# A change to a kernel

A Trainium2 kernel in raw Bass. Each change is traced through the code before it is run; then its result is given, and at the end why.

## The inputs

From the reference program:

~~~python
D_MODEL = 1024
BATCH = 1
SEQ = 1024
DEPTH = 1
DEC_BATCH = 8
DEC_SEQ = 16
PAST_LEN = 1024
CHUNK = 64
D_MIX = D_MODEL
D_ATTN = D_MIX // 2
D_POOL = D_MIX - D_ATTN
HEAD_DIM = 64
N_Q_HEADS = D_ATTN // HEAD_DIM
N_KV_HEADS = 2
Q_PER_KV = N_Q_HEADS // N_KV_HEADS
D_KV = N_KV_HEADS * HEAD_DIM
WINDOW = 128
WIN_CHUNKS = WINDOW // CHUNK
ROPE_THETA = 10000.0
POOL_WINDOWS = (2, 4, 8, 16)
N_POOL_GROUPS = len(POOL_WINDOWS)
POOL_GROUP = D_POOL // N_POOL_GROUPS
POOL_HIST = max(POOL_WINDOWS) - 1
D_IN = D_ATTN + 2 * D_KV + D_ATTN + D_POOL + D_POOL
LN_EPS = 1e-5
DN_ALPHA = (2 * DEPTH) ** 0.25
DN_BETA = (8 * DEPTH) ** -0.25
NEG_INF = -1e30
kernel_name = "hybrid_swa_sink_pool_streaming_step"
_drawn_inputs = setup_inputs
def setup_inputs(seed: int = 0) -> dict:
    key = jax.random.key(seed)
    ks = jax.random.split(key, 16)
    f32 = jnp.float32
    rows = min(WINDOW, PAST_LEN)
    nrm = lambda k, s, sc: jax.random.normal(k, s, f32) * sc
    w_in = nrm(ks[7], (DEPTH, D_MODEL, D_IN), D_MODEL ** -0.5)
    v0 = D_ATTN + D_KV
    w_in = w_in.at[:, :, v0:v0 + D_KV].multiply(DN_BETA)
    return {
        "x_prompt": nrm(ks[0], (BATCH, SEQ, D_MODEL), 1.0),
        "x_sample": nrm(ks[1], (DEC_BATCH, DEC_SEQ, D_MODEL), 1.0),
        "cache_k": nrm(ks[2], (DEPTH, DEC_BATCH, rows, N_KV_HEADS, HEAD_DIM), 1.0),
        "cache_v": nrm(ks[3], (DEPTH, DEC_BATCH, rows, N_KV_HEADS, HEAD_DIM), DN_BETA),
        "state_pool": nrm(ks[4], (DEPTH, DEC_BATCH, POOL_HIST, D_POOL), 1.0),
        "c_prompt": nrm(ks[5], (BATCH, D_MODEL), 1.0),
        "c_sample": nrm(ks[6], (DEC_BATCH, D_MODEL), 1.0),
        "w_ada": nrm(ks[8], (DEPTH, D_MODEL, 3 * D_MODEL), 0.5 * D_MODEL ** -0.5),
        "b_ada": nrm(ks[9], (DEPTH, 3 * D_MODEL), 0.02),
        "w_in": w_in,
        "attn_sinks": nrm(ks[10], (DEPTH, N_Q_HEADS), 0.5),
        "w_pool": nrm(ks[11], (DEPTH, N_POOL_GROUPS, POOL_GROUP, POOL_GROUP), POOL_GROUP ** -0.5),
        "pool_scale": 1.0 + nrm(ks[12], (DEPTH, D_POOL), 0.1),
        "w_out": nrm(ks[13], (DEPTH, D_MIX, D_MODEL), DN_BETA * D_MIX ** -0.5),
        "ln_g": 1.0 + nrm(ks[14], (DEPTH, D_MODEL), 0.05),
        "ln_b": nrm(ks[15], (DEPTH, D_MODEL), 0.02),
    }
def setup_inputs(seed=0):
    import zlib
    import numpy as np
    out = dict(_drawn_inputs(seed))
    spreads = {}
    factors = {'state_pool': 5.01, 'attn_sinks': 8.0, 'pool_scale': 8.0, 'ln_b': 2.869}
    for name, (base, spread) in spreads.items():
        noise = np.random.default_rng([zlib.crc32(name.encode()), seed]).standard_normal(out[name].shape)
        drawn = base * np.exp(spread * noise) if base else spread * noise
        out[name] = __import__('jax').numpy.asarray(drawn.astype(out[name].dtype))
    for name, factor in factors.items():
        out[name] = (out[name] * factor).astype(out[name].dtype)
    return out
~~~

## The kernel

This version passes the check below. Parts that the changes do not touch are left out, as marked.

~~~python
import concourse.bass as bass
from concourse import mybir
import itertools
import numpy as np
F32 = mybir.dt.float32
F32R = mybir.dt.float32r
ALU = mybir.AluOpType
ACT = mybir.ActivationFunctionType
AX = mybir.AxisListType
P = 128
D = 1024
SEQ = 1024
NSEQ = 8
LS = 16
TOK = SEQ + NSEQ * LS
KT = D // P
TILES = TOK // P
NCH = 3
CW = TOK // NCH
PW2 = SEQ - 2 * CW
HD = 64
QB = 64
NQ = 16
WIN = 128
# ... lines 25 to 29 left out
GROWS = 1 + NSEQ
GQ = GROWS * D // P
# ... lines 32 to 43 left out
HX = 5
# ... lines 45 to 63 left out
UNITS = unit_list()
NU = len(UNITS)
BLOCK_OF = {"k": [K_BLK], "v": [V_BLK], "ga": GA_BLK, "q": Q_BLK, "u": U_BLK, "gp": GP_BLK}
def block_of(n):
    kind, j, _ = UNITS[n]
# ... lines 69 to 91 left out
for n in SLOTS:
    m = n + 1
# ... lines 94 to 109 stand in the diff
    if i >= NQ:
        return WIN, LS
# ... lines 112 to 116 left out
NEW = WIN - QB
OUTPUTS = [(t, 512 * half, 512) for t in range(TILES) for half in range(2)]
OUTPUTS[-1:] = [(TILES - 1, 512, 256), (TILES - 1, 768, 256)]
def wo_low_count(k):
    return k + 1
def seconds(i):
    return sum(keys_of(s)[1] > 0 for s in range(i + 1))
# ... lines 124 to 130 stand in the diff
                y_out, kT_out, vT_out, upT_out, usT_out, kcT_out, vc_out):
    top = [nc.sbuf_base + 31 & ~31]
    def place(name, shape, dt=F32, at=None):
        size = 4
        for s in shape[1:]:
            size *= s
        if at is None:
            at = top[0]
            top[0] = (at + size + 31) & ~31
        return nc.alloc_sbuf_tensor_at(name, shape, dt, offset=at)
    def region(size):
        at = top[0]
# ... lines 143 to 145 left out
    h_hi = place("h_hi", [P, NCH, KT, CW], F32R, at=r_h)
# ... lines 147 to 150 left out
    xs = place("xs", [P, TILES, D], at=r_mx)
# ... lines 152 to 159 left out
    hx = place("hx", [P, HX, CW], at=r_v)
# ... lines 161 to 170 left out
    r_ks = top[0]
    xT = place("xT", [P, len(EARLY), CW], at=r_p)
    assert len(EARLY) * CW * 4 <= r_k - r_p
    Ks = place("Ks", [P, NSP, 2, WIN])
# ... lines 175 to 180 stand in the diff
    sinT = place("sinT", [P, TOK], at=r_u + 4 * CW * 4 + TOK * 4)
    assert 4 * CW * 4 + 2 * TOK * 4 <= 3 * UB * 4
    uext = place("uext", [P, UW], at=r_u)
    sA = place("sA", [P, UW], at=r_u + UB * 4)
    sB = place("sB", [P, UW], at=r_u + 2 * UB * 4)
    gateB = place("gateB", [P, 2, D], at=r_u)
# ... lines 187 to 197 left out
    w_hi = place("w_hi", [P, 2, KT, P], F32R, at=r_hl)
# ... lines 199 to 202 left out
    part = place("part", [P, 2, 512])
    gq = place("gq", [P, 5, GQ], at=r_part)
    PT1b = place("PT1b", [P, 512], at=r_part)
    PT2b = place("PT2b", [P, 256], at=r_part + 512 * 4)
    PT3b = place("PT3b", [P, 256], at=r_part + 768 * 4)
# ... lines 208 to 216 stand in the diff
    s1T = place("s1T", [P, KT, 9])
    psc2 = place("psc2", [P, 4])
# ... lines 219 to 230 left out
    es = place("es", [P, 2, 4])
# ... lines 232 to 238 left out
    proj_ps = nc.alloc_psum_tensor("proj_ps", [P, 3, 512], F32)
    s_ps = nc.alloc_psum_tensor("s_ps", [P, 4, 512], F32)
    t_ps = s_ps[:, 2:4, :]
# ... lines 242 to 248 stand in the diff
    ld_wo = [sem(f"ld_wo{k}") for k in range(KT)]
    ld_kv = [sem(f"ld_kv{i}") for i in range(NSP)]
    ld_hist = sem("ld_hist"); ld_ln = sem("ld_ln")
    ld_xf = [sem(f"ld_xf{i}") for i in range(2)]
    st_y = [sem(f"st_y{i}") for i in range(2)]
# ... lines 254 to 260 stand in the diff
    dve_step = sem("dve_step"); c_done = sem("c_done"); stats_done = sem("stats_done"); mod_done = sem("mod_done")
    hx_done = sem("hx_done"); hlo_v = sem("hlo_v"); dve_free = sem("dve_free"); rope_done = sem("rope_done")
    d_done = sem("d_done"); max_done = sem("max_done"); p_done = sem("p_done"); pt2_done = sem("pt2_done"); mix_done = sem("mix_done")
    vte_done = sem("vte_done"); mlo_v = sem("mlo_v"); mlo_p = sem("mlo_p"); r_done = sem("r_done"); g_done = sem("g_done"); wlo_v = sem("wlo_v"); wlo_e = sem("wlo_e"); consts_v = sem("consts_v")
    pool_step = sem("pool_step"); rstd_done = sem("rstd_done"); wlo_done = sem("wlo_done"); hlo_p = sem("hlo_p"); sum_done = sem("sum_done")
    yb_done = sem("yb_done")
    def keys_sets(i):
        return (PT1, PT2, PT3) if i % 2 == 0 else (PT1b, PT2b, PT3b)
    def cols(c):
        return slice(CW * c, CW * (c + 1))
# ... lines 271 to 273 left out
        return wo_raw[:, (NBLK + k) % RAW, :] if k < RAW else wo_rest[:, k - RAW, :]
    def unit_bank(n):
# ... lines 276 to 287 stand in the diff
        else:
            eng.wait_ge(wlo_done, b + 1 - sum(x < b for x in DVE_LOW))
    block = nc.Block()
    with block as block:
# ... lines 292 to 299 stand in the diff
            def load_w(b):
                if b >= RAW:
# ... lines 302 to 324 left out
            def store_u(s):
                g = GROUPS[s]
                sp.wait_ge(act_free, freed_count(unit_index("u", g, NCH - 1))[1])
# ... lines 328 to 336 stand in the diff
            load_ada(0)
# ... lines 338 to 348 stand in the diff
            load_w(3)
            sp.dma_start(wp[:], w_pool).then_inc(ld_small, 16)
# ... lines 351 to 357 left out
            for g in range(4):
                sp.dma_start(g_parts[g], part[32 * g:32 * g + GROWS, :, :]).then_inc(st_parts, 16)
# ... lines 360 to 428 left out
            sp.wait_ge(st_y[1], 16 * (TILES // 2))
# ... lines 430 to 434 left out
        def _(pe):
            def ada(a, slices=range(KT)):
                if a < 4:
                    w = wada[a]
                else:
                    w = wada_late
                    pe.wait_ge(ld_late, 16 * (a - 3))
                if a == 0:
                    pe.wait_ge(c_done, 1)
                if 1 <= a < 4:
                    pe.wait_ge(ada_evac, a)
                elif a == 4:
                    pe.wait_ge(dve_free, freed_count(SPARE_UNIT)[1])
                elif a == 5:
# ... lines 449 to 456 stand in the diff
                    mm.then_inc(ada_done, 1)
            def select(a):
                pe.wait_ge(ada_evac, a + 1)
# ... lines 460 to 481 stand in the diff
                            i = t - 3 * c
                            mm = pe.transpose(b[:, P * i:P * (i + 1)], xs[:, t, P * k:P * (k + 1)], ident[:])
# ... lines 484 to 490 stand in the diff
                        mm = pe.transpose(early_bank(e)[:, P * t:P * (t + 1)], xs[:, t, P * k:P * (k + 1)], ident[:])
                    mm.then_inc(xe_done, 1)
            def first_products(n, part):
                b, c = block_of(n), n // 2
                if part is w_hi:
# ... lines 496 to 503 stand in the diff
                    pe.wait_ge(hhi_done, hi_count(("p", c, k)))
                    pe.matmul(unit_bank(n)[:, 0:CW], part[:, b % 2, k, :], h_hi[:, c, k, :], start=(part is w_hi and k == 0), stop=False)
# ... lines 506 to 508 left out
                    pe.wait_ge(act_free if act else dve_free, v)
# ... lines 510 to 521 stand in the diff
                for k in slices:
                    if c == 2 and k % 4 == 0:
                        pe.wait_ge(hhi_done, hi_count(("s", 2, k // 4)))
# ... lines 525 to 532 stand in the diff
                w = block_of(n) % 2
                for k in slices:
                    pe.wait_ge(hlo_p, LOW_ORDER.index(("p", c, k)) + 1)
                    if c == 2:
                        pe.wait_ge(hlo_v, k // 4 + 1)
                    mm = pe.matmul(bank[:, 0:CW], w_hi[:, w, k, :], h_lo[:, c, k, :], start=False, stop=(k == KT - 1))
                if slices[-1] == KT - 1:
                    mm.then_inc(unit_done, 1)
# ... lines 541 to 543 left out
            def low_pair(c, a):
                for n in (2 * c, 2 * c + 1):
                    low_products(n, (2 * a, 2 * a + 1))
            def keep_busy(count):
                pe.wait_ge(consts_v, 1)
                for _ in range(count):
                    pe.matmul(proj_ps[:, 2, :], vnew[:, 0, :], vnew[:, 4:8, :].rearrange("p c d -> p (c d)"), start=True, stop=True)
            def bridge(count):
                pe.wait_ge(ada_evac, 1)
                for _ in range(count):
                    pe.matmul(s_ps[:, 1, 0:P], vnew[:, 0, :], vnew[:, 4, :], start=True, stop=True)
            def unit(n):
                kind, j, c = UNITS[n]
                bank = unit_bank(n)
                wait_bank(n)
                if kind == "z":
                    pe.wait_ge(d_done, GROUPS.index(j) + 1)
                    pe.wait_ge(ld_small, 16)
                    dd = sB if j % 2 == 0 else sA
                    mm = pe.matmul(bank[:, 0:CW], wp[:, j, :], dd[:, cols(c)], start=True, stop=True)
                else:
# ... lines 565 to 568 left out
                    for k in range(KT):
                        if n in TRANSPOSED_IN and k - 1 in T_SLICES:
                            p_transposes(2 * TRANSPOSED_IN[n] + T_SLICES.index(k - 1))
                        hi, lo = h_hi[:, c, k, :], h_lo[:, c, k, :]
                        pe.matmul(bank[:, 0:CW], w_hi[:, w, k, :], hi, start=(k == 0), stop=False)
                        pe.matmul(bank[:, 0:CW], w_hi[:, w, k, :], lo, start=False, stop=False)
                        mm = pe.matmul(bank[:, 0:CW], w_lo[:, w, k, :], hi, start=False, stop=(k == KT - 1))
                mm.then_inc(unit_done, 1)
            def v_transposes(m):
# ... lines 578 to 584 stand in the diff
                for i in range(4 if m < 2 else 1):
                    t0 = P * (4 * m + i)
                    mm = pe.transpose(t_ps[:, m % 2, P * i:P * (i + 1)], vT[:, t0:t0 + P], ident[:])
                mm.then_inc(vt_done, 1)
            def scores(i):
# ... lines 590 to 599 left out
                for p in range(2 if i < NQ else 0):
                    for kv in range(2):
# ... lines 602 to 604 left out
                        mm = pe.matmul(s_ps[:, s_bank(i, kv), 192 * p:192 * p + nk], qP[r, i, 2 * p:2 * p + 2, :],
# ... lines 606 to 636 left out
            def values(i):
# ... lines 638 to 659 left out
                if i >= NQ:
                    for e in range(2):
# ... lines 662 to 666 left out
                        for kv in range(2):
                            w = slice(P * kv + HD * e, P * kv + HD * (e + 1))
                            d = slice(HD * kv, HD * (kv + 1))
                            mm = pe.matmul(o_ps[d, c0 + HD * e:c0 + HD * (e + 1)], vnew[:, 2 * (i - NQ) + e, d], last[:, w], start=False, stop=True,
# ... lines 671 to 674 left out
                for col, d, w in heads:
                    mm = pe.matmul(o_ps[d, c0:c0 + 256], Vc[0:k1, max(i - 2, 0), d], first[0:k1, w], start=True, stop=not k2, tile_position=(0, col))
                if k2:
                    for col, d, w in heads:
                        mm = pe.matmul(o_ps[d, c0:c0 + 256], Vc[0:QB, i, d], last[0:QB, w], start=False, stop=True, tile_position=(0, col))
                mm.then_inc(pv_done, 1)
# ... lines 681 to 687 left out
            def output(ms, k):
                for m in ms:
# ... lines 690 to 694 left out
                    mm = pe.matmul(o, m_lo[:, t % 2, k, :], wo_hi[:, k, w], start=False, stop=(k == KT - 1))
                    if k == KT - 1:
                        mm.then_inc(y_done, 1)
            def first_outputs(ms, slices):
                for k in slices:
# ... lines 700 to 752 stand in the diff
            after = {6: [(v_transposes, 0), (v_transposes, 1)], 7: [(ada, 4), (v_transposes, 2)], 11: [(ada, 5)]}
# ... lines 754 to 782 left out
        def _(act):
            def normalise(t):
                act.wait_ge(rstd_done, t + 1)
                act.activation(xs[:, t, :], xs[:, t, :], ACT.Identity, bias=nmr[:, t:t + 1], scale=rstd[:, t:t + 1]).then_inc(xn_done, 1)
            def evac_ada(a):
                act.wait_ge(ada_done, a + 1)
                if a >= 2:
# ... lines 790 to 823 stand in the diff
                    act.wait_ge(unit_done, LAST_UNIT[b - 2] + 1)
                act.activation(w_hi[:, b % 2], w_raw[:, b % RAW], ACT.Copy).then_inc(whi_done, 1)
            def evac_unit(n):
                kind, j, c = UNITS[n]
                src = unit_bank(n)[:, 0:CW]
                if kind in ("k", "q", "z"):
                    return
                act.wait_ge(unit_done, n + 1)
                if kind == "v":
                    act.activation(vT[:, cols(c)], src, ACT.Copy).then_inc(act_free, 1)
                elif kind in ("ga", "gp"):
# ... lines 835 to 837 left out
                    act.activation(th[:, i % 2, :], src, ACT.Tanh, scale=0.5).then_inc(th_done, 1)
# ... lines 839 to 852 left out
            def first_keys(i):
                k1, _ = keys_of(i)
# ... lines 855 to 861 left out
            def exps(i):
# ... lines 863 to 869 left out
                act.activation(es[:, i % 2, 0:nj], sdl[:, i % 2, 0:nj], ACT.Exp).then_inc(es_done, 1)
                for j in range(nj):
                    src = s_ps[:, s_bank(i, j // 2), 192 * (j % 2):192 * (j % 2) + nk] if i < NQ else s_ps[:, s_bank(i, j), 0:nk]
# ... lines 873 to 875 left out
            def wo_high(k):
                act.wait_ge(ld_wo[k], 16)
                act.activation(wo_hi[:, k, :], w_out_raw(k), ACT.Copy).then_inc(whi_done, 1)
            def mixed_high(t):
                act.wait_ge(mix_done, t + 1 if t < TILES - 1 else NSTEP // 2)
                act.wait_ge(dve_free, freed_count(unit_index("z", GROUPS[3], t // 3))[1])
# ... lines 882 to 922 stand in the diff
            after = {7: 4, 11: 5}
# ... lines 924 to 949 left out
        def _(dve):
            steps = [0]
            def link(ins):
                steps[0] += 1
                ins.then_inc(dve_step, 1)
                dve.wait_ge(dve_step, steps[0])
# ... lines 956 to 960 left out
            def mean_var(t, pieces=2):
# ... lines 962 to 964 left out
                dve.tensor_scalar(veps[:, t:t + 1], mv[:, b, 1:2], EPS, None, ALU.add).then_inc(stats_done, 1)
            def x_stats(t):
                dve.wait_ge(ld_x[t], 16)
                stats(t, xs[:, t, :])
            def w_low(b):
                dve.wait_ge(whi_done, b + 1)
                dve.tensor_tensor(w_lo[:, b % 2], w_raw[:, b % RAW], w_hi[:, b % 2].bitcast(F32), ALU.subtract).then_inc(wlo_e, 1)
            def modulation(a):
                dve.wait_ge(sel_done, a + 1)
# ... lines 974 to 1005 stand in the diff
                    dve.tensor_copy(xT[:, e, :], early_bank(e)[:, 0:CW]).then_inc(xc_v, 1)
            def samples_low(half):
                dve.wait_ge(hhi_done, hi_count(("s", 2, half)))
                ks = slice(4 * half, 4 * half + 4)
                dve.tensor_tensor(h_lo[:, 2, ks, PW2:CW], hs[:, half], h_hi[:, 2, ks, PW2:CW].bitcast(F32), ALU.subtract).then_inc(hlo_v, 1)
            def evac_unit(n):
                kind, j, c = UNITS[n]
                src = unit_bank(n)[:, 0:CW]
                if kind in ("v", "u"):
                    return
                if kind in ("k", "q"):
# ... lines 1017 to 1024 left out
                    dve.tensor_tensor(rt2[:, r, :], src, cosT[:, cols(c)], ALU.mult).then_inc(dve_free, 1)
# ... lines 1026 to 1030 left out
                    pw = CW if c < 2 else PW2
                    nq = CW // QB
                    a, b = (x[:, r, 0:pw].rearrange("p (q t) -> p q t", t=QB) for x in (rt1, rt2))
                    last = dve.tensor_tensor(qP[:, nq * c:nq * c + pw // QB, j, :], a, b, ALU.add)
                    if c == 2:
                        a, b = (x[:, r, pw:CW].rearrange("p (s t) -> p s t", t=LS) for x in (rt1, rt2))
                        last = dve.tensor_tensor(qS[:, :, j, :], a, b, ALU.add)
# ... lines 1038 to 1068 left out
            def mix(j):
                dve.wait_ge(pv_done, 2 * j + 2)
                for s in range(2):
# ... lines 1072 to 1075 left out
                    for m in range(e):
                        g = mixed[:, 0:4, t0 + t * m:t0 + t * (m + 1)]
                        o = o_ps[:, 256 * s + 4 * t * m:256 * s + 4 * t * (m + 1)].rearrange("p (j t) -> p j t", t=t)
                        last = dve.scalar_tensor_tensor(g, o, 0.5, g, ALU.mult, ALU.mult)
# ... lines 1080 to 1100 left out
            def maxima(i):
# ... lines 1102 to 1108 left out
                else:
                    nj, sink = 2, nss
                    src, out = s[:, :, 0:nk], mxs[:, b, 0:2]
# ... lines 1112 to 1140 left out
            dve.memset(mhalf[:], -0.5)
            dve.memset(vnew[:], 0.0).then_inc(consts_v, 1)
# ... lines 1143 to 1174 stand in the diff
            evac_unit(4)
            dve.memset(PT2[QB:P, 0:256], 0.0)
            after = {6: [0, 1], 7: [2]}
            for n in range(6, NU):
                if n == 9:
                    dve.tensor_scalar(psc2[:], psc[:], 0.5, None, ALU.mult)
                    dve.tensor_scalar(nsp[:], skp[:], -1.0, None, ALU.mult)
                    link(dve.tensor_scalar(nss[:], sks[:], -1.0, None, ALU.mult))
                kind, j, c = UNITS[n]
# ... lines 1184 to 1234 left out
        def _(pool):
            steps = [0]
            def link(ins):
                steps[0] += 1
                ins.then_inc(pool_step, 1)
                pool.wait_ge(pool_step, steps[0])
# ... lines 1241 to 1247 left out
            def w_low(b):
                pool.wait_ge(whi_done, b + 1)
                pool.tensor_tensor(w_lo[:, b % 2], w_raw[:, b % RAW], w_hi[:, b % 2].bitcast(F32), ALU.subtract).then_inc(wlo_done, 1)
            def h_low(*which):
                for i in which:
# ... lines 1253 to 1263 stand in the diff
                g = GROUPS[s]
                if s == 0 and part == 0:
                    pool.wait_ge(rope_done, 15)
                    link(pool.memset(uext[:, 0:HIST], 0.0))
                pool.wait_ge(act_free, freed_count(unit_index("u", g, 1 + part))[1])
                if part:
# ... lines 1270 to 1272 left out
                src, lag = uext, 1
                for m in range(g + 1):
# ... lines 1275 to 1277 left out
                    ins = pool.tensor_tensor(dst[:, a:b], src[:, a:b], src[:, a - lag:b - lag], ALU.add)
                    if m < g or not part:
                        link(ins)
                    src, lag = dst, 2 * lag
                if part:
                    ins.then_inc(sum_done, 1)
            def gate_rows():
                pool.wait_ge(ld_parts, 32)
                link(pool.tensor_tensor(gq[:, 0:2, :], gq[:, 0:2, :], gq[:, 2:4, :], ALU.add))
                link(pool.tensor_tensor(gq[:, 0, :], gq[:, 0, :], gq[:, 1, :], ALU.add))
                pool.tensor_tensor(gq[:, 0, :], gq[:, 0, :], gq[:, 4, :], ALU.add).then_inc(gate_sum, 1)
            pool.wait_ge(consts_v, 1)
# ... lines 1290 to 1302 stand in the diff
                    window_sums(s, 0)
                w_low(b)
# ... lines 1305 to 1329 left out
def tables():
    pos = np.concatenate([np.arange(SEQ), np.tile(1024 + np.arange(LS), NSEQ)]).astype(np.float32)
    half = HD // 2
    inv = (10000.0 ** (-np.arange(half) / half)).astype(np.float32)
    ang = (inv[:, None] * pos[None, :]).astype(np.float64)
    perm = head_dims()
    rows = np.r_[perm, perm]
# ... lines 1337 to 1353 stand in the diff
    kc = A(cache_k)[0][..., perm].reshape(NSEQ, WIN, P)
    vcn = A(cache_v)[0].reshape(NSEQ, WIN, P)
# ... lines 1356 to 1362 stand in the diff
        "w_in": A(w_in)[0][:, projection_columns()].reshape(KT, P, NBLK, P).transpose(2, 1, 0, 3),
        "w_out": A(w_out)[0][np.r_[pair, 512:1024]].reshape(KT, P, D),
        "w_pool": A(w_pool)[0].transpose(1, 0, 2),
        "kcT": kc.transpose(0, 2, 1),
        "vc": vcn,
        "kc_tail": kc[:, LS:, :],
# ... lines 1369 to 1372 left out
        "brow_d": np.tile(A(b_ada)[0][2 * D:], GROWS).reshape(P, GQ),
# ... lines 1374 to 1395 left out
~~~

## The check

Each version is built for the chip and then run in the instruction-level simulator with its race detector on. The run must end, and the outputs must be finite and agree with the reference within bounds. A version can fail by a data race, a semaphore race, a deadlock, NaN or inf, wrong values, a read of memory that it has not written, or a refusal by the build. The simulator fills memory that was never written with NaN and refuses most reads of bytes that still belong to an earlier tile.

## Change 1, to the kernel above

~~~diff
--- before.py
+++ after.py
@@ -94,16 +94,20 @@
     while n < LATE_SLOT and block_of(m) is None:
         WITHIN.setdefault(n, []).append(m)
         m += 1
-T_ORDER = [("p", c, k) for a in range(3) for c in range(2) for k in (2 * a, 2 * a + 1)]
-T_ORDER += [("p", 2, 0), ("p", 2, 1)] + [("p", c, k) for c in range(2) for k in (6, 7)]
-T_ORDER += [("s", 2, 0)] + [("p", 2, k) for k in range(2, 4)] + [("s", 2, 1)] + [("p", 2, k) for k in range(4, KT)]
-HI_ORDER = T_ORDER[:18] + [T_ORDER[m] for m in (18, 19, 20, 22, 21, 23, 24, 25)]
-LOW_ORDER = [x for x in T_ORDER if x[0] == "p"]
+LATER = [("p", c, k) for c in range(2) for k in range(2)] + [("e", 1, k) for k in range(2, KT)]
+LATER += [("p", 2, 0), ("p", 2, 1), ("s", 2, 0), ("p", 2, 2), ("p", 2, 3), ("s", 2, 1)] + [("p", 2, k) for k in range(4, KT)]
+HI_ORDER = [("p", c, k) for a in range(3) for c in range(2) for k in (2 * a, 2 * a + 1)]
+HI_ORDER += [("p", 2, 0), ("p", 2, 1), ("s", 2, 0)] + [("p", c, k) for c in range(2) for k in (6, 7)]
+HI_ORDER += [("p", 2, 2), ("p", 2, 3), ("s", 2, 1)] + [("p", 2, k) for k in range(4, KT)]
+LOW_ORDER = [x for x in HI_ORDER if x[0] == "p"]
 SPARE_UNIT = 2
 BANK_BEFORE = {5: 3, 6: 0}
 DVE_LOW = (1, 2)
-EARLY = (4, 5, 8, 9, 14, 15)
-LATER = [tau for tau in range(len(T_ORDER)) if tau not in EARLY]
+EARLY = [("p", 0, k) for k in range(2, KT)]
+DVE_COPIES = (4, 5)
+def full_count(m):
+    return m + 1 if m <= DVE_COPIES[-1] else m - 3
+ADA_PIECES = (0, KT // 2, 3 * KT // 4, KT)
 def hi_count(x):
     return HI_ORDER.index(x) + 1
 def keys_of(i):
@@ -124,7 +128,7 @@
 WO_HIGH_AFTER = {unit_index("gp", GROUPS[3], 0): range(0, 3), unit_index("z", GROUPS[3], 0): range(4, 5), LAST_PROJ: range(5, KT)}
 WO_LOW_AFTER = {unit_index("gp", GROUPS[3], 0): (0, 1, 2), NU - 1: (3, 4, 5, 6, 7)}
 assert max(WO_HIGH_AFTER) == LAST_PROJ and 3 * KT * CW == KT * TOK and 3 * D == KT * CW
-CONST_ENDS = list(itertools.accumulate((9 * KT, P, 9, 24, 4, 4, 2)))
+CONST_ENDS = list(itertools.accumulate((9 * KT, P, 24, 4, 4, 2)))
 CONST_PARTS = list(zip(CONST_ENDS, CONST_ENDS[1:]))
 def hybrid_step(nc, x_all, consts_d, w_ada, w_in, w_out, w_pool, kcT, vc, kc_tail, vc_tail,
                 histT, ln_g, ln_b, brow_d, cos_d, sin_d,
@@ -175,6 +179,8 @@
     hs = place("hs", [P, 2, KT // 2, P], at=r_ks)
     Vs = place("Vs", [P, NSP, 2, P])
     r_u = region(3 * UB * 4)
+    xT1 = place("xT1", [P, KT - 2, CW], at=r_ks + KT * P * 4)
+    assert KT * P * 4 + (KT - 2) * CW * 4 <= r_u + 4 * CW * 4 - r_ks
     rt1 = place("rt1", [P, 2, CW], at=r_u)
     rt2 = place("rt2", [P, 2, CW], at=r_u + 2 * CW * 4)
     cosT = place("cosT", [P, TOK], at=r_u + 4 * CW * 4)
@@ -208,9 +214,9 @@
     wp = place("wp", [P, 4, P])
     vnew = place("vnew", [P, NSEQ, P])
     PT3 = place("PT3", [P, 256])
-    consts = place("consts", [P, 9 * KT + P + 9 + 24 + 4 + 4 + 2])
+    consts = place("consts", [P, 9 * KT + P + 24 + 4 + 4 + 2])
     cT = consts[:, 0:9 * KT].rearrange("p (k s) -> p k s", s=9)
-    ident, sel, bT, psc, skp, sks = (consts[:, a:b] for a, b in CONST_PARTS)
+    ident, bT, psc, skp, sks = (consts[:, a:b] for a, b in CONST_PARTS)
     thc = place("thc", [P, KT, 9])
     cpad = place("cpad", [P, KT, 32])
     shT = place("shT", [P, KT, 9])
@@ -242,7 +248,7 @@
     o_ps = nc.alloc_psum_tensor("o_ps", [P, 512], F32)
     sem = nc.alloc_semaphore
     ld_c = sem("ld_c"); ld_small = sem("ld_small"); ld_cs = sem("ld_cs"); st_parts = sem("st_parts"); ld_parts = sem("ld_parts"); gate_sum = sem("gate_sum"); st_rows = sem("st_rows"); ld_gate = sem("ld_gate")
-    ld_ada = [[sem(f"ld_ada{i}_{h}") for h in range(2)] for i in range(4)]
+    ld_ada = [[sem(f"ld_ada{i}_{h}") for h in range(3)] for i in range(4)]
     ld_late = sem("ld_late")
     ld_x = [sem(f"ld_x{i}") for i in range(TILES)]
     ld_w = [sem(f"ld_w{i}") for i in range(RAW)]
@@ -254,7 +260,7 @@
     st_u = sem("st_u"); st_misc = sem("st_misc"); st_k = sem("st_k"); st_v = sem("st_v"); ld_vs = sem("ld_vs")
     ada_done = sem("ada_done"); sel_done = sem("sel_done"); xt_done = sem("xt_done"); unit_done = sem("unit_done")
     vt_done = sem("vt_done"); s_done = sem("s_done"); t_done = sem("t_done"); pv_done = sem("pv_done"); y_done = sem("y_done")
-    xe_done = sem("xe_done"); hxe_done = sem("hxe_done"); xc_a = sem("xc_a"); xc_v = sem("xc_v")
+    xe_done = sem("xe_done"); hxe_done = sem("hxe_done"); xc_a = sem("xc_a"); xc_v = sem("xc_v"); xc1_a = sem("xc1_a"); hxe_v = sem("hxe_v")
     thc_done = sem("thc_done"); xn_done = sem("xn_done"); ada_evac = sem("ada_evac"); hs_done = sem("hs_done")
     hhi_done = sem("hhi_done"); whi_done = sem("whi_done"); act_free = sem("act_free"); th_done = sem("th_done")
     exp_done = sem("exp_done"); es_done = sem("es_done"); pt1_done = sem("pt1_done"); mhi_done = sem("mhi_done")
@@ -276,12 +282,18 @@
         return s_ps[:, 0, :] if n == SPARE_UNIT else proj_ps[:, 2 if n == SPARE_UNIT + 1 else n % 3, :]
     def early_bank(e):
         return proj_ps[:, e % 2, :]
-    def transposed_bank(tau):
-        if tau == 2:
+    def transposed_bank(m):
+        if m == 2:
             return s_ps[:, 0, :]
-        return proj_ps[:, 2, :] if tau == 3 else t_ps[:, tau % 2, :]
+        return proj_ps[:, 2, :] if m == 3 else t_ps[:, m % 2, :]
     def copied(eng, e):
-        eng.wait_ge(xc_a if e < 3 else xc_v, e % 3 + 1)
+        eng.wait_ge(xc_v if e % 2 else xc_a, e // 2 + 1)
+    def copied_second(eng, k):
+        m = LATER.index(("e", 1, k))
+        if m in DVE_COPIES:
+            eng.wait_ge(hx_done, full_count(m))
+        else:
+            eng.wait_ge(xc1_a, m - DVE_COPIES[-1])
     def w_low_done(eng, b):
         if b in DVE_LOW:
             eng.wait_ge(wlo_e, DVE_LOW.index(b) + 1)
@@ -292,8 +304,8 @@
         @block.sync
         def _(sp):
             def load_ada(a):
-                for h in range(2):
-                    k = slice(KT // 2 * h, KT // 2 * (h + 1))
+                for h in range(3):
+                    k = slice(ADA_PIECES[h], ADA_PIECES[h + 1])
                     sp.dma_start(wada[a][:, k, :], w_ada[a][:, k, :]).then_inc(ld_ada[a][h], 16)
             def load_x(t):
                 sp.dma_start(xs[:, t, :], x_all[t]).then_inc(ld_x[t], 16)
@@ -328,9 +340,9 @@
                 sp.dma_start(upT_out[g], uext[:, UE - HIST:UE]).then_inc(st_u, 16)
                 sp.dma_start(usT_out[g], samples_u()[:, :, LS:HIST + LS]).then_inc(st_u, 16)
             load_x(0)
-            sp.dma_start(consts[:], consts_d).then_inc(ld_c, 16)
             load_x(1)
             load_x(2)
+            sp.dma_start(consts[:], consts_d).then_inc(ld_c, 16)
             load_x(3)
             load_x(4)
             load_x(5)
@@ -338,11 +350,11 @@
             load_w(0)
             load_w(1)
             load_ada(1)
-            load_ada(2)
             load_x(6)
             load_x(7)
+            load_x(8)
+            load_ada(2)
             load_ada(3)
-            load_x(8)
             load_w(2)
             sp.dma_start(cosT[:], cos_d).then_inc(ld_cs, 16)
             sp.dma_start(sinT[:], sin_d).then_inc(ld_cs, 16)
@@ -449,8 +461,8 @@
                     pe.wait_ge(ada_evac, 4)
                 b = a % 2 if a >= 4 else 1
                 for k in slices:
-                    if a < 4 and k % (KT // 2) == 0:
-                        pe.wait_ge(ld_ada[a][k // (KT // 2)], 16)
+                    if a < 4 and k in ADA_PIECES:
+                        pe.wait_ge(ld_ada[a][ADA_PIECES.index(k)], 16)
                     g = 32 * (k % 4)
                     mm = pe.matmul(s_ps[g:g + 32, b, :], cpad[:, k, :], w[:, k, :], start=(k < 4), stop=(k >= 4), tile_position=(0, g))
                 if slices[-1] == KT - 1:
@@ -460,22 +472,26 @@
                 if a:
                     pe.wait_ge(mod_done, a)
                 for m in range(4):
-                    mm = pe.matmul(o_ps[:, 9 * m:9 * m + 9], part[:, a % 2, P * m:P * (m + 1)], sel[:], start=True, stop=True)
+                    mm = pe.transpose(o_ps[:, P * m:P * (m + 1)], part[:, a % 2, P * m:P * (m + 1)], ident[:])
                 mm.then_inc(sel_done, 1)
-            def x_transpose(*taus):
-                for tau in taus:
-                    kind, c, k = T_ORDER[tau]
-                    b = transposed_bank(tau)
-                    m = LATER.index(tau)
-                    if tau == 0:
+            def x_transpose(*ms):
+                for m in ms:
+                    kind, c, k = LATER[m]
+                    b = transposed_bank(m)
+                    if m == 0:
                         pe.wait_ge(ld_c, 16)
-                    if m >= 4:
-                        pe.wait_ge(hx_done, m - 1 if m >= 6 else m - 3)
+                    if 4 <= m < 6:
+                        pe.wait_ge(hx_done, full_count(m - 4))
+                        pe.wait_ge(hhi_done, hi_count(LATER[m - 4]))
+                    elif m >= 6 and m - 2 in DVE_COPIES or m >= 12:
+                        pe.wait_ge(hx_done, full_count(m - 2))
+                    elif m >= 8:
+                        pe.wait_ge(xc1_a, m - 2 - DVE_COPIES[-1])
                     if kind == "s":
                         pe.wait_ge(xn_done, TILES)
                         for i in range(4):
-                            m = 4 * k + i
-                            mm = pe.transpose(b[:, P * i:P * (i + 1)], xs[:, TILES - 1, P * m:P * (m + 1)], ident[:])
+                            q = 4 * k + i
+                            mm = pe.transpose(b[:, P * i:P * (i + 1)], xs[:, TILES - 1, P * q:P * (q + 1)], ident[:])
                     else:
                         for t in range(3 * c, min(3 * c + 3, TILES - 1)):
                             pe.wait_ge(xn_done, t + 1)
@@ -484,7 +500,7 @@
                     mm.then_inc(xt_done, 1)
             def early_transpose(*es):
                 for e in es:
-                    k = T_ORDER[EARLY[e]][2]
+                    _, _, k = EARLY[e]
                     if e >= 2:
                         copied(pe, e - 2)
                     for t in range(3):
@@ -496,8 +512,9 @@
                     pe.wait_ge(whi_done, b + 1)
                     if c == 0:
                         copied(pe, 4 + n)
-                    elif n == 3:
-                        pe.wait_ge(hx_done, 4)
+                    else:
+                        pe.wait_ge(hx_done, n + 1)
+                        pe.wait_ge(hhi_done, hi_count(("p", c, n - 2)))
                 else:
                     w_low_done(pe, b)
                 for k in range(2):
@@ -510,12 +527,12 @@
             def weights_ready(b):
                 pe.wait_ge(whi_done, b + 1)
                 w_low_done(pe, b)
-            def high_products(n, slices, taus=()):
+            def high_products(n, slices, ms=()):
                 kind, j, c = UNITS[n]
                 bank = unit_bank(n)
                 b = block_of(n)
                 w = b % 2
-                taus = list(taus)
+                ms = list(ms)
                 if slices[0] == 0:
                     wait_bank(n)
                     weights_ready(b)
@@ -525,8 +542,8 @@
                     pe.wait_ge(hhi_done, hi_count(("p", c, k)))
                     pe.matmul(bank[:, 0:CW], w_hi[:, w, k, :], h_hi[:, c, k, :], start=(k == 0), stop=False)
                     pe.matmul(bank[:, 0:CW], w_lo[:, w, k, :], h_hi[:, c, k, :], start=False, stop=False)
-                    if taus:
-                        x_transpose(taus.pop(0))
+                    if ms:
+                        x_transpose(ms.pop(0))
             def low_products(n, slices):
                 kind, j, c = UNITS[n]
                 bank = unit_bank(n)
@@ -578,7 +595,7 @@
                 if m == 2:
                     pe.wait_ge(vte_done, 1)
                 else:
-                    pe.wait_ge(hx_done, len(LATER))
+                    pe.wait_ge(hx_done, full_count(len(LATER) - 1))
                     pe.wait_ge(hhi_done, len(HI_ORDER))
                 if m == 0:
                     pe.wait_ge(act_free, NCH)
@@ -700,53 +717,55 @@
                     pe.wait_ge(whi_done, NBLK + k + 1)
                     pe.wait_ge(wlo_v, wo_low_count(k))
                     output(ms, k)
-            keep_busy(8)
+            keep_busy(9)
             x_transpose(0, 1)
             early_transpose(0, 1)
+            keep_busy(1)
+            early_transpose(2, 3)
             ada(0, range(0, 4))
-            early_transpose(2, 3)
+            early_transpose(4, 5)
             ada(0, range(4, KT))
-            early_transpose(4, 5)
+            x_transpose(2, 3)
             select(0)
-            x_transpose(2, 3)
-            bridge(5)
+            bridge(7)
             first_products(0, w_hi)
-            first_products(1, w_hi)
-            x_transpose(6, 7)
             first_products(2, w_hi)
-            first_products(3, w_hi)
+            x_transpose(4, 5)
             first_products(0, w_lo)
             first_products(2, w_lo)
-            ada(1, range(0, 4))
-            ada(1, range(4, KT))
+            first_products(1, w_hi)
+            first_products(3, w_hi)
+            x_transpose(6, 7)
+            ada(1, range(0, 6))
+            x_transpose(8, 9)
             first_products(1, w_lo)
             first_products(3, w_lo)
+            ada(1, range(6, KT))
+            low_pair(0, 0)
             select(1)
-            low_pair(0, 0)
             low_pair(1, 0)
-            ada(2)
             high_pair(0, 1)
-            x_transpose(10, 11)
-            select(2)
             high_pair(1, 1)
             low_pair(0, 1)
             low_pair(1, 1)
+            ada(2)
+            x_transpose(10, 11)
+            select(2)
+            x_transpose(12)
             high_pair(0, 2)
             ada(3)
             high_pair(1, 2)
-            x_transpose(12, 13)
             select(3)
-            x_transpose(16, 17)
             low_pair(0, 2)
             low_pair(1, 2)
-            x_transpose(18, 19)
+            x_transpose(13, 14)
             high_pair(0, 3)
             high_pair(1, 3)
-            x_transpose(20)
+            x_transpose(15)
             low_pair(0, 3)
-            x_transpose(21)
+            x_transpose(16)
             low_pair(1, 3)
-            high_products(4, range(KT), range(22, len(T_ORDER)))
+            high_products(4, range(KT), range(17, len(LATER)))
             low_products(4, range(KT))
             high_products(5, range(KT))
             low_products(5, range(KT))
@@ -790,34 +809,45 @@
                     act.wait_ge(sel_done, min(a - 1, 4))
                 b = a % 2 if a >= 4 else 1
                 act.activation(part[:, a % 2, :], s_ps[:, b, :], ACT.Identity, scale=0.5).then_inc(ada_evac, 1)
-            def h_high(*which):
-                for m in which:
-                    kind, c, k = HI_ORDER[m]
-                    tau = T_ORDER.index(HI_ORDER[m])
+            def h_high(*xs_):
+                for x in xs_:
+                    kind, c, k = x
                     if kind == "s":
                         act.wait_ge(hs_done, k + 1)
                         act.activation(h_hi[:, 2, 4 * k:4 * k + 4, PW2:CW], hs[:, k], ACT.Copy).then_inc(hhi_done, 1)
                     else:
-                        pw = CW if c < 2 else PW2
-                        act.wait_ge(hx_done, LATER.index(tau) + 1)
-                        i = LOW_ORDER.index(HI_ORDER[m])
-                        act.activation(h_hi[:, c, k, 0:pw], hx[:, i % HX, 0:pw], ACT.Copy).then_inc(hhi_done, 1)
+                        act.wait_ge(hx_done, full_count(LATER.index(x)))
+                        i = LOW_ORDER.index(x)
+                        act.activation(h_hi[:, c, k, 0:PW2], hx[:, i % HX, 0:PW2], ACT.Copy).then_inc(hhi_done, 1)
+            def first_high(*ms):
+                for m in ms:
+                    _, c, k = LATER[m]
+                    act.wait_ge(mod_done, 1)
+                    act.wait_ge(xt_done, m + 1)
+                    act.activation(h_hi[:, c, k, :], transposed_bank(m)[:, 0:CW], ACT.Identity, bias=shT[:, k, 0:1],
+                                   scale=s1T[:, k, 0:1]).then_inc(hhi_done, 1)
             def early_copy(e):
                 act.wait_ge(xe_done, e + 1)
                 act.activation(xT[:, e, :], early_bank(e)[:, 0:CW], ACT.Copy).then_inc(xc_a, 1)
-            def early_high(*es):
-                for e in es:
-                    _, c, k = T_ORDER[EARLY[e]]
+            def second_copy(*ms):
+                for m in ms:
+                    act.wait_ge(xt_done, m + 1)
+                    act.activation(xT1[:, LATER[m][2] - 2, :], transposed_bank(m)[:, 0:CW], ACT.Copy).then_inc(xc1_a, 1)
+            def kept_high(c, *ks):
+                for k in ks:
                     act.wait_ge(mod_done, k // 2 + 1)
-                    copied(act, e)
-                    act.activation(h_hi[:, c, k, :], xT[:, e, :], ACT.Identity, bias=shT[:, k, 0:1], scale=s1T[:, k, 0:1]).then_inc(hhi_done, 1)
-            def early_full(*es):
-                for e in es:
-                    _, c, k = T_ORDER[EARLY[e]]
-                    i = LOW_ORDER.index(T_ORDER[EARLY[e]])
+                    if c == 0:
+                        copied(act, k - 2)
+                    else:
+                        copied_second(act, k)
+                    src = (xT, xT1)[c][:, k - 2, :]
+                    act.activation(h_hi[:, c, k, :], src, ACT.Identity, bias=shT[:, k, 0:1], scale=s1T[:, k, 0:1]).then_inc(hhi_done, 1)
+            def kept_full(*ks):
+                for k in ks:
+                    i = LOW_ORDER.index(("p", 1, k))
                     if i >= HX:
                         act.wait_ge(hlo_p, i - HX + 1)
-                    act.activation(hx[:, i % HX, :], xT[:, e, :], ACT.Identity, bias=shT[:, k, 0:1], scale=s1T[:, k, 0:1]).then_inc(hxe_done, 1)
+                    act.activation(hx[:, i % HX, :], xT1[:, k - 2, :], ACT.Identity, bias=shT[:, k, 0:1], scale=s1T[:, k, 0:1]).then_inc(hxe_done, 1)
             def w_high(b):
                 act.wait_ge(ld_w[b % RAW], 16 * (b // RAW + 1))
                 if b >= 2:
@@ -882,41 +912,43 @@
                 if t >= 2:
                     act.wait_ge(y_done, 2 * (t - 1))
                 act.activation(m_hi[:, t % 2], mixed[:, :, P * t:P * (t + 1)], ACT.Copy).then_inc(mhi_done, 1)
+            normalise(0)
+            normalise(1)
             act.wait_ge(ld_c, 16)
             act.activation(thc[:], cT[:], ACT.Tanh, scale=0.5).then_inc(thc_done, 1)
-            normalise(0)
-            normalise(1)
             normalise(2)
+            normalise(3)
             early_copy(0)
-            normalise(3)
-            early_copy(1)
             normalise(4)
             early_copy(2)
             normalise(5)
+            early_copy(4)
             evac_ada(0)
             w_high(0)
+            first_high(0, 1, 2, 3)
             w_high(1)
-            h_high(0, 1, 2, 3)
+            second_copy(6, 7, 8, 9)
             evac_ada(1)
-            early_high(0, 1)
-            early_full(0, 1)
-            h_high(6, 7)
-            evac_ada(2)
-            early_high(2, 3)
-            early_full(2, 3)
-            h_high(10, 11)
+            kept_high(0, 2, 3)
+            kept_high(1, 2, 3)
+            kept_full(2, 3)
             normalise(6)
             normalise(7)
+            evac_ada(2)
+            normalise(8)
+            kept_high(0, 4, 5)
+            kept_high(1, 4, 5)
+            kept_full(4, 5)
             evac_ada(3)
-            h_high(12, 13)
-            normalise(8)
-            early_high(4, 5)
-            early_full(4, 5)
-            h_high(16, 17, 18, 19)
+            h_high(("p", 2, 0), ("p", 2, 1), ("s", 2, 0))
+            kept_high(0, 6, 7)
+            kept_high(1, 6, 7)
+            kept_full(6, 7)
+            h_high(("p", 2, 2), ("p", 2, 3))
             evac_unit(1)
-            h_high(20, 21)
+            h_high(("s", 2, 1))
             evac_unit(3)
-            h_high(*range(22, len(HI_ORDER)))
+            h_high(*[("p", 2, k) for k in range(4, KT)])
             w_high(2)
             evac_unit(5)
             w_high(3)
@@ -974,32 +1006,44 @@
                 if a == 0:
                     dve.wait_ge(ld_c, 16)
                 ks = slice(2 * a, 2 * a + 2)
-                sums = o_ps[:, 0:36].rearrange("p (k s) -> p k s", s=9)
+                groups = o_ps[:].rearrange("p (k g s) -> p k s g", g=4, s=32)[:, :, 0:9, :]
+                sums = o_ps[:].rearrange("p (k r) -> p k r", r=P)[:, :, 16:25]
+                link(dve.tensor_reduce(sums, groups, AX.X, ALU.add))
                 for m, (dst, one) in enumerate(((shT, 0.0), (s1T, 1.0))):
                     bias = bT[:, KT * m + 2 * a:KT * m + 2 * a + 2].unsqueeze(2).to_broadcast([P, 2, 9])
                     last = dve.scalar_tensor_tensor(dst[:, ks, :], sums[:, 2 * m:2 * m + 2, :], one, bias, ALU.add, ALU.add)
                 last.then_inc(mod_done, 1)
-            def h_full(*taus):
-                for tau in taus:
-                    kind, c, k = T_ORDER[tau]
-                    b = tau % 2
+            def h_full(*ms):
+                for m in ms:
+                    kind, c, k = LATER[m]
+                    b = transposed_bank(m)
+                    dve.wait_ge(xt_done, m + 1)
                     if kind == "s":
                         ks = slice(4 * k, 4 * k + 4)
                         dve.wait_ge(mod_done, 2 * k + 2)
-                        dve.wait_ge(xt_done, LATER.index(tau) + 1)
                         v = hs[:, k].rearrange("p k (s t) -> p k s t", t=LS)
-                        x = t_ps[:, b, :].rearrange("p (k s t) -> p k s t", k=4, t=LS)
+                        x = b.rearrange("p (k s t) -> p k s t", k=4, t=LS)
                         dve.tensor_tensor(v, x, s1T[:, ks, 1:9].unsqueeze(3).to_broadcast([P, 4, NSEQ, LS]), ALU.mult).then_inc(hx_done, 1)
-                        dve.wait_ge(hx_done, LATER.index(tau) + 1)
+                        dve.wait_ge(hx_done, full_count(m))
                         dve.tensor_tensor(v, v, shT[:, ks, 1:9].unsqueeze(3).to_broadcast([P, 4, NSEQ, LS]), ALU.add).then_inc(hs_done, 1)
                         continue
-                    i = LOW_ORDER.index(T_ORDER[tau])
+                    if kind == "e":
+                        dve.tensor_copy(xT1[:, k - 2, :], b[:, 0:CW]).then_inc(hx_done, 1)
+                        continue
+                    i = LOW_ORDER.index(LATER[m])
                     pw = CW if c < 2 else PW2
                     if i >= HX:
                         dve.wait_ge(hlo_p, i - HX + 1)
                     dve.wait_ge(mod_done, k // 2 + 1)
-                    dve.wait_ge(xt_done, LATER.index(tau) + 1)
-                    dve.tensor_scalar(hx[:, i % HX, 0:pw], transposed_bank(tau)[:, 0:pw], s1T[:, k, 0:1], shT[:, k, 0:1], ALU.mult, ALU.add).then_inc(hx_done, 1)
+                    dve.tensor_scalar(hx[:, i % HX, 0:pw], b[:, 0:pw], s1T[:, k, 0:1], shT[:, k, 0:1], ALU.mult, ALU.add).then_inc(hx_done, 1)
+            def kept_full(*ks):
+                for k in ks:
+                    i = LOW_ORDER.index(("p", 0, k))
+                    if i >= HX:
+                        dve.wait_ge(hlo_p, i - HX + 1)
+                    dve.wait_ge(mod_done, k // 2 + 1)
+                    copied(dve, k - 2)
+                    dve.tensor_scalar(hx[:, i % HX, :], xT[:, k - 2, :], s1T[:, k, 0:1], shT[:, k, 0:1], ALU.mult, ALU.add).then_inc(hxe_v, 1)
             def early_copy(*es):
                 for e in es:
                     dve.wait_ge(xe_done, e + 1)
@@ -1143,32 +1187,35 @@
             link(dve.memset(cpad[:], 0.0))
             dve.memset(PT3[0:QB, :], 0.0)
             dve.memset(Vc[QB:P, NQ - 1, :], 0.0)
+            for t in range(4):
+                x_stats(t)
             dve.wait_ge(thc_done, 1)
             dve.scalar_tensor_tensor(cpad[:, :, 0:9], thc[:], 1.0, cT[:], ALU.add, ALU.mult).then_inc(c_done, 1)
+            x_stats(4)
+            early_copy(1)
+            x_stats(5)
+            early_copy(3, 5)
             for m in range(HIST):
                 last = dve.memset(invc[:, m:m + 1], 1.0 / (m + 1))
             link(last)
-            for t in range(6):
-                x_stats(t)
-            early_copy(3, 4, 5)
             modulation(0)
             h_full(0, 1, 2, 3)
+            h_full(*DVE_COPIES)
             w_low(1)
             modulation(1)
-            h_full(6, 7)
-            x_stats(6)
+            kept_full(2, 3)
+            for t in range(6, TILES):
+                x_stats(t)
             modulation(2)
-            h_full(10, 11)
-            x_stats(7)
-            x_stats(8)
-            h_full(12, 13)
+            kept_full(4, 5)
+            h_full(10, 11, 12)
             modulation(3)
-            h_full(*range(16, 20))
+            kept_full(6, 7)
+            h_full(13, 14)
             samples_low(0)
-            h_full(20)
-            h_full(21, 22, 23)
+            h_full(15, 16, 17)
             samples_low(1)
-            h_full(24, 25)
+            h_full(18, 19)
             evac_unit(0)
             evac_unit(2)
             w_low(2)
@@ -1253,11 +1300,10 @@
                     x = LOW_ORDER[i]
                     _, c, k = x
                     pw = CW if c < 2 else PW2
-                    tau = T_ORDER.index(x)
-                    if tau in EARLY:
-                        pool.wait_ge(hxe_done, EARLY.index(tau) + 1)
+                    if x in LATER:
+                        pool.wait_ge(hx_done, full_count(LATER.index(x)))
                     else:
-                        pool.wait_ge(hx_done, LATER.index(tau) + 1)
+                        pool.wait_ge(hxe_done if c else hxe_v, k - 1)
                     pool.wait_ge(hhi_done, hi_count(x))
                     pool.tensor_tensor(h_lo[:, c, k, 0:pw], hx[:, i % HX, 0:pw], h_hi[:, c, k, 0:pw].bitcast(F32), ALU.subtract).then_inc(hlo_p, 1)
             def window_sums(s, part):
@@ -1290,13 +1336,13 @@
             for t in range(6):
                 inv_std(t)
             w_low(0)
-            h_low(*range(8))
+            h_low(*range(6))
             inv_std(6)
-            h_low(8, 9)
+            h_low(6)
             inv_std(7)
-            h_low(10)
+            h_low(7)
             inv_std(8)
-            h_low(*range(11, len(LOW_ORDER)))
+            h_low(*range(8, len(LOW_ORDER)))
             for b in range(len(DVE_LOW) + 1, NBLK):
                 s = (b - 12) // 2 if b < NBLK - 1 else 3
                 if b >= 12 and (b % 2 == 0):
@@ -1337,17 +1383,13 @@
     cos = np.cos(ang).astype(np.float32)[rows % half]
     sin = np.sin(ang).astype(np.float32)[rows % half] * np.where(rows < half, -1.0, 1.0).astype(np.float32)[:, None]
     ident = np.eye(P, dtype=np.float32)
-    sel = np.zeros((P, 9), np.float32)
-    for g in range(4):
-        for s in range(9):
-            sel[32 * g + s, s] = 1.0
-    return cos, np.ascontiguousarray(sin), ident, sel
+    return cos, np.ascontiguousarray(sin), ident
 def kernel(x_prompt, x_sample, cache_k, cache_v, state_pool, c_prompt, c_sample, w_ada, b_ada, w_in, attn_sinks, w_pool,
            pool_scale, w_out, ln_g, ln_b):
     import concourse.bacc as bacc
     from concourse.bass_utils import run_bass_kernel_spmd
     A = np.asarray
-    cos, sin, ident, sel = tables()
+    cos, sin, ident = tables()
     perm = head_dims()
     c_all = np.concatenate([A(c_prompt), A(c_sample)], 0)
     sinks = A(attn_sinks)[0]
@@ -1356,7 +1398,7 @@
     pair = np.concatenate([np.r_[HD * j:HD * (j + 1), HD * (4 + j):HD * (5 + j)] for j in range(4)])
     arrays = {
         "x_all": np.concatenate([A(x_prompt)[0], A(x_sample).reshape(-1, D)], 0).reshape(TILES, P, D),
-        "consts_d": np.concatenate([c_all.T.reshape(KT, P, 9).transpose(1, 0, 2).reshape(P, 9 * KT), ident, sel, A(b_ada)[0].reshape(24, P).T,
+        "consts_d": np.concatenate([c_all.T.reshape(KT, P, 9).transpose(1, 0, 2).reshape(P, 9 * KT), ident, A(b_ada)[0].reshape(24, P).T,
                                     A(pool_scale)[0].reshape(4, P).T, np.repeat(sinks.reshape(4, 2).T, QB, axis=0),
                                     np.tile(np.repeat(sinks.reshape(2, 4).T, LS, axis=0), (2, 1))], 1),
         "w_ada": A(w_ada)[0][:, modulation_columns()].reshape(KT, P, 6, 512).transpose(2, 1, 0, 3),
~~~

### Trace

1. Diff in order.
- Order lists: T_ORDER is replaced by LATER (20 entries), HI_ORDER (26), LOW_ORDER (24), EARLY, `full_count`, ADA_PIECES.
- `sel` leaves consts; `xT1` is placed at r_ks+4096.
- `ld_ada` grows to 3 per slab; `xc1_a` and `hxe_v` are new.
- `transposed_bank` and `copied` are re-indexed, `copied_second` is new; SP loads are reordered.
- `select` now transposes into all 512 columns of o_ps; `x_transpose` and `first_products` waits change; the PE schedule is new.
- ACT: `first_high`, `second_copy`, `kept_high`, `kept_full`.
- DVE: `modulation` reduces inside o_ps; `h_full` and `kept_full` change.
- Pool: the `h_low` waits and order change. Host: `sel` is removed.

2. Lists by hand. LATER: 0..3 = (p,0,0),(p,0,1),(p,1,0),(p,1,1); 4..9 = (e,1,2..7); 10,11 = (p,2,0..1); 12 = s0; 13,14 = (p,2,2..3); 15 = s1; 16..19 = (p,2,4..7). HI_ORDER: 0..3, then (0,2),(0,3),(1,2),(1,3) at 4..7, k=4,5 at 8..11, (2,0),(2,1),s0 at 12..14, k=6,7 at 15..18, (2,2),(2,3) at 19,20, s1 at 21, the rest at 22..25. ACT issues `first_high(0..3)`, `kept_high` pairs, `h_high(p20,p21,s0)`, `kept_high` 6,7, p22, p23, s1, the rest: exactly that order, so each `hi_count` names its own increment.

3. Does `full_count` match? DVE increments hx_done for m=0..5 (1..6), then m=10 gives 7 = 10-3, and m=19 gives 16. ACT increments xc1_a for m=6..9, and `m - DVE_COPIES[-1]` gives 1..4. hxe_v and hxe_done each count k=2..7 as k-1. The counts agree.

4. Bank reuse in `x_transpose`. m=4,5 reuse t_ps 0,1 and wait for both readers, `hx_done` 1,2 and `hhi_done` 1,2. m=6,7 wait hx_done 5,6. m=8..11 wait xc1_a 1..4. m=12 waits hx_done 7, m=14 waits 9, m=19 waits full_count(17)=14. `first_products`: unit 0 uses proj bank 0, last held by early 4 (xc_a 3); unit 1 bank 1, early 5 (xc_v 3); unit 2 s_ps bank 0, m=2 (hx_done 3, hhi_done 3); unit 3 proj bank 2, m=3 (4 and 4). Every reader is waited for.

5. Does the hx ring of five slots hold with three writers? DVE i=5 waits hlo_p 1; ACT i=6,7 wait 2,3; DVE i=8,9 wait 4,5; ACT i=10,11 wait 6,7; DVE i=12,13 wait 8,9, i=14,15 wait 10,11; ACT i=16,17 wait 12,13; DVE i=18 waits 14, i=23 waits 19. Each is `i - HX + 1`, and Pool produces hlo_p in LOW_ORDER. No overwrite.

6. Deadlock in the opening? ACT normalises 0,1, then does thc; DVE has stats 0..3 before `thc_done`. Normalise(4) needs stats 4, after c_done, which thc feeds. DVE early_copy(1) needs xe_done 2, which PE can reach with xn_done 3. Early 4 needs xc_a 2, early 5 xc_v 2; both copies precede anything dependent on them. Pool reaches inv_std(6) after low 5, which needs hxe_v 2, issued before `x_stats(6)` on DVE without needing it. PE `ada(2)` comes after low_pair(1,1), hlo_p 8; Pool needs inv_std(7), whose stats need no PE work. ACT normalises 6,7 before `evac_ada(2)`, and x_transpose(10,11) needs xn_done 7,8 and xc1_a 3,4. No cycle.

7. Tail. DVE h_full(12) waits xt_done 13; PE issues m=12 before ada(3). m=12 needs xn_done 9 and hx_done 7, the latter from h_full(10), which waits hlo_p 8. ACT's evac_unit(1) needs unit_done 2 from low_pair(0,3), hlo_p 16, which needs hxe_v 6, already issued by DVE. m=17..19 are popped after k=0,1,2 of unit 4, before its k=4 needs h_hi. It advances.

8. ADA pieces: slices 0..3, 4..5, 6..7 have semaphores 0,1,2. `ada(1, range(0,6))` waits at k=0,4; `range(6,KT)` waits at k=6. Correct.

9. `select`: each transpose puts part[r,j] at column r, and four fill one 2 KiB bank. The padded cpad rows are zero, so all part rows are written. `groups` is [P,4,9,4] over columns 32g+s; `sums` goes to columns 16..24 of each 128, disjoint from the read columns 0..8 of each 32, in fp32, a 4-byte dtype as the Trainium skill's PSUM page requires of VectorE writes. `link` orders the reduction before its readers. `mod_done` guards the next select. The math equals the old selector product.

10. xT1: 6*384*4 = 9216 bytes after hs's 4096. Its tail may cover rt1/rt2 but ends within r_u+6144, before cosT, by the assertion. DVE evac_unit(0) comes after h_full(19), hlo_p 19, which implies hxe_done 6, so ACT has finished reading. It also lies over Vs; the Vs loads and their guards are left out. samples_low(1) waits hhi_done 22, after ACT's last xT1 read, so a load guarded like the hs reuse is ordered. The printed lines do not settle more.

11. Two readers of one bank: `first_high(m)` and `h_full(m)` both wait mod_done 1 and xt_done m+1, then read `transposed_bank(m)` for m=0..3 with no order between them. No bytes are written by either, so this is no value hazard. The Trainium skill's PSUM page says ScalarE and VectorE reads of one bank and quadrant can raise PSUM_COLLISION on the chip. Whether the simulator's detector counts two reads is not shown. This stays open as the largest risk.

12. Values: ACT rounds h_hi from its own affine result and Pool subtracts it from the separately computed hx, so the low part absorbs the rounding difference.

13. Weighing: counts, ring, banks and schedule close. The riskiest new access is the paired read of t_ps, s_ps bank 0 and proj bank 2; its later overwrites are closed by waits on both `hx_done` and `hhi_done`. The forecast leans to a pass, with a bank conflict as the main alternative.

Verdict before the run: it passes the check (chance of passing: 66 in 100).

### Result

The version failed with a data race.

~~~text
PsumBankConflict: PSUM bank conflict (core 0): Activation READ(s_ps) and the earlier DVE READ(s_ps) both use PSUM bank 5, partitions 0-31, and nothing orders them: the earlier instruction is DVE instruction #58 and engine Activation is only synchronized with DVE instructions through #57.
Prior Instruction I-3812 : DVE TensorScalarPtr wait:S[mod_done]>=1 out=[dt.float32@hx_63_set:[[1920, 128], [1, 384]]] in=[dt.float32@s_ps_set+1024:[[2048, 128], [1, 384]], dt.float32@s1T_107_set:[[72, 128], [1, 1]], dt.float32@shT_106_set:[[72, 128], [1, 1]]] op0=AluOpType.mult reverse0=False op1=AluOpType.add reverse1=False apply_transpose=False is_tensor_scalar_addr=False is_scalar_tensor_tensor=False is_tensor_tensor_scan=False negate_second_output=False  update:S[hx_done]++1
Current Instruction I-3199 : ACT Activation wait:S[xt_done]>=1 out=[dt.float32r@h_hi_49_set:[[9216, 128], [1, 384]]] in=[dt.float32@s_ps_set+1024:[[2048, 128], [1, 384]], dt.float32@shT_106_set:[[72, 128], [1, 1]], dt.float32@s1T_107_set:[[72, 128], [1, 1]], 0] func=ActivationFunctionType.Identity  update:S[hhi_done]++1
~~~

## Trying a fix

Step 11 found this fault. PSUM bank 5 is s_ps bank 2, `t_ps` bank 0: `first_high(0)` against `h_full(0)`, DVE #58. The `mod_done` wait covers DVE only through #57. `first_high` must also wait for the `hx_done` of its own m; all four banks need it.

~~~diff
--- before.py
+++ after.py
@@ -825,4 +825,5 @@
                     act.wait_ge(mod_done, 1)
                     act.wait_ge(xt_done, m + 1)
+                    act.wait_ge(hx_done, full_count(m))
                     act.activation(h_hi[:, c, k, :], transposed_bank(m)[:, 0:CW], ACT.Identity, bias=shT[:, k, 0:1],
                                    scale=s1T[:, k, 0:1]).then_inc(hhi_done, 1)
~~~

For m = 0..3, `full_count(m)` is m + 1, the increment of the DVE read of that bank. Those DVE reads need only `mod_done` 1 and `xt_done`, with ring indices below `HX`, so no cycle arises. Later PE writes already wait for both readers. The remaining risk is a hidden fault: the `xT1` overlap with left-out load guards, or the reduction inside `o_ps`. A pass remains the likelier result. Chance of passing: 77 in 100.

The patched version passed the check.

The run confirms the order that the added wait on `hx_done` gives, though the patched version was not run on a chip. The patch cures the fault: for m = 0 to 3 the ACT read starts only after the DVE read has ended. It gives up the overlap of these two reads. Another place to mend is the input of `first_high`, which could be the `hx` slot in SBUF after the same wait, with a plain copy in place of the scale and bias, since `hx` already holds the affine result.

## Why change 1 failed

The deciding rule is in the Trainium skill's PSUM page: two engines may not be in one bank × quadrant at once, reads against reads included. That page measures the overlap on trn2 as `PSUM_COLLISION` with mostly wrong data in the readers. This kernel on a chip: not run.

In the earlier passing kernel DVE alone read these four transposes out of PSUM: `h_high` took its value from `hx` in SBUF after `hx_done`.

The trace in hindsight. Step 11 reached the exact pair and left it open as the largest risk, but it wrote "No bytes are written by either, so this is no value hazard". That is false: the PSUM page says colliding reads return wrong data. The detector's view of two reads was indeed not shown before the run, but the pair was a fault by the chip's rule whatever the detector did.

Step 13 then wrote that "counts, ring, banks and schedule close", which is false for the banks. It held that the pair's later overwrites are closed by waits on both `hx_done` and `hhi_done`. Those waits order PE after the two readers, not the readers with each other, so they answer another question. Step 4 has the same gap: it checks reuse of the banks only.

Step 6 says of `inv_std(7)` that its "stats need no PE work". On DVE, `x_stats(7)` stands behind `modulation(1)`, which waits for `select(1)` on PE. PE issues `select(1)` before `low_pair(1, 1)`, so the conclusion, no cycle, holds. The counts of steps 2 and 3 and the ring of step 5 hold as well, and the patched version relies on them.

To carry over. When a change lets a second engine read or write a PSUM bank in a 32-partition quadrant that another engine also uses, find the wait that orders the two accesses with each other, even if both are reads. Waits shared by both, or waits of the next writer on both, do not do this.
